# A change to a kernel

A Trainium2 kernel in raw Bass. Each change is traced through the code before it is run; then its result is given, and at the end why.

## The inputs

From the reference program:

~~~python
D_MODEL = 1024
BATCH = 1
SEQ = 256
DEPTH = 1
NORM_EPS = 1e-5
ATT_HEAD_DIM = 128
ATT_HEADS_PER_GROUP = 4
DILATED_GROUPS = ((128, 1), (512, 4), (2048, 16))
N_ATT_GROUPS = len(DILATED_GROUPS)
N_ATT_HEADS = N_ATT_GROUPS * ATT_HEADS_PER_GROUP
ATT_OUT_WIDTH = ATT_HEADS_PER_GROUP * ATT_HEAD_DIM
REL_BUCKETS = 32
REL_MAX_DIST = 2048
RET_HEADS = 4
RET_DK = 128
RET_DV = 256
RET_CHUNK = 128
ROPE_BASE = 10000.0
PROJ_SPLITS = (
    N_ATT_HEADS * ATT_HEAD_DIM, N_ATT_HEADS * ATT_HEAD_DIM, N_ATT_HEADS * ATT_HEAD_DIM,
    RET_HEADS * RET_DK, RET_HEADS * RET_DK,
    RET_HEADS * RET_DV, RET_HEADS * RET_DV,
    D_MODEL, D_MODEL,
)
PROJ_WIDTH = sum(PROJ_SPLITS)
PROJ_OFFSETS = tuple(int(v) for v in np.cumsum(PROJ_SPLITS)[:-1])
N_EXPERTS = 32
TOP_K = 4
D_EXPERT = 1024
SWIGLU_LIMIT = 7.0
SWIGLU_ALPHA = 1.702
MOE_BLOCK = 256
kernel_name = "hybrid_dilated_retention_moe_block"
_drawn_inputs = setup_inputs
def setup_inputs(seed: int = 0) -> dict:
    key = jax.random.key(seed)
    ks = jax.random.split(key, 16)
    D = D_MODEL
    nrm = jax.random.normal
    ret_w = RET_HEADS * RET_DV
    return {
        "x": nrm(ks[0], (BATCH, SEQ, D), jnp.float32),
        "norm_mix_g": 1.0 + 0.02 * nrm(ks[1], (DEPTH, D), jnp.float32),
        "w_in": nrm(ks[2], (DEPTH, D, PROJ_WIDTH), jnp.float32) * D ** -0.5,
        "rel_bias": 0.5 * nrm(ks[3], (REL_BUCKETS, N_ATT_HEADS), jnp.float32),
        "w_att_branch": nrm(ks[4], (DEPTH, ATT_OUT_WIDTH, D), jnp.float32) * ATT_OUT_WIDTH ** -0.5,
        "w_ret_branch": nrm(ks[5], (DEPTH, ret_w, D), jnp.float32) * ret_w ** -0.5,
        "w_out": nrm(ks[6], (DEPTH, D, D), jnp.float32) * D ** -0.5,
        "norm_ffn_g": 1.0 + 0.02 * nrm(ks[7], (DEPTH, D), jnp.float32),
        "w_router": nrm(ks[8], (DEPTH, D, N_EXPERTS), jnp.float32) * D ** -0.5,
        "b_router": 0.01 * nrm(ks[9], (DEPTH, N_EXPERTS), jnp.float32),
        "w1": nrm(ks[10], (DEPTH, N_EXPERTS, D, 2 * D_EXPERT), jnp.float32) * D ** -0.5,
        "b1": 0.01 * nrm(ks[11], (DEPTH, N_EXPERTS, 2 * D_EXPERT), jnp.float32),
        "w2": nrm(ks[12], (DEPTH, N_EXPERTS, D_EXPERT, D), jnp.float32) * D_EXPERT ** -0.5,
        "b2": 0.01 * nrm(ks[13], (DEPTH, N_EXPERTS, D), jnp.float32),
        "norm_final_g": 1.0 + 0.02 * nrm(ks[14], (D,), jnp.float32),
    }
def setup_inputs(seed=0):
    import zlib
    import numpy as np
    out = dict(_drawn_inputs(seed))
    spreads = {}
    factors = {'b1': 8.0, 'b2': 8.0, 'norm_final_g': 2.874}
    for name, (base, spread) in spreads.items():
        noise = np.random.default_rng([zlib.crc32(name.encode()), seed]).standard_normal(out[name].shape)
        drawn = base * np.exp(spread * noise) if base else spread * noise
        out[name] = jnp.asarray(drawn.astype(out[name].dtype))
    for name, factor in factors.items():
        out[name] = (out[name] * factor).astype(out[name].dtype)
    return out
~~~

## The kernel

This version passes the check below. Parts that the changes do not touch are left out, as marked.

~~~python
from contextlib import ExitStack
import numpy as np
import concourse.bass as bass
from concourse import mybir
ALU = mybir.AluOpType
ACT = mybir.ActivationFunctionType
AX = mybir.AxisListType
F32 = mybir.dt.float32
BF16 = mybir.dt.bfloat16
I32 = mybir.dt.int32
U32 = mybir.dt.uint32
P = 128
D = 1024
T = 256
KC = D // P
TT = T // P
EPS = 1e-5
HALF = 512
SLOTS = 4
GROUPS = 3
N_ATT_HEADS = SLOTS * GROUPS
WINDOWS = ((128, 1), (512, 4), (2048, 16))
ATT_SCALE = 128.0 ** -0.5
REL_BUCKETS, REL_MAX_DIST = 32, 2048
MASKED = -1.0e30
RH = 4
DV = 256
N_EXP = 32
TOP_K = 4
F = 1024
CAP = 64
FQ = F // P
LIMIT = 7.0
ALPHA = 1.702
MAX_EXTRA = 16
GROUP_COLS = [0, 512, 1024, 1536, 2048, 2560, 4608, 5120,
              3072, 3584, 4096, 5632, 6144, 6656, 7168,
              7680, 8192, 8704, 9216]
N_GROUPS = len(GROUP_COLS)
QK_GROUPS = 8
W_BUFS = 4
def host_constants():
    f = np.float32
    p = np.arange(P)
    t = np.arange(T)
    ident = np.eye(P, dtype=f)
    rot = np.zeros((P, P), f)
    rot[p[1::2], p[0::2]] = -1.0
    rot[p[0::2], p[1::2]] = 1.0
    inv = (f(10000.0) ** (-np.arange(0, P, 2, dtype=f) / f(P))).astype(f)
    ang = (t.astype(f)[:, None] * inv[None]).astype(f)
    cos = np.repeat(np.cos(ang).T, 2, axis=0).astype(f)
    sin = np.repeat(np.sin(ang).T, 2, axis=0).astype(f)
    log_g = np.log(1.0 - 2.0 ** (-5.0 - np.arange(RH)))
    dist = t[None, :] - p[:, None]
    decay = np.where(dist[:, None] >= 0, np.exp(np.maximum(dist, 0)[:, None] * log_g[None, :, None]), 0.0)
    decay = (decay * P ** -0.5).astype(f).reshape(P, RH * T)
    before = (p[:, None] < p[None, :]).astype(f)
    ones = np.ones((P, P), f)
    slot = np.tile(np.arange(CAP, dtype=f), (P, 2))
    first_row = np.zeros((P, CAP), f)
    first_row[0] = 1.0
    early = np.concatenate([rot, cos, sin, ident[::-1]], axis=1)
    lasting = np.concatenate([ident, before, ones, slot, first_row], axis=1)
    d = 255 - np.arange(384)
    exact = REL_BUCKETS // 2
    large = exact + (np.log(np.maximum(d, 1).astype(f) / f(exact)) / f(np.log(REL_MAX_DIST / exact))
                     * f(REL_BUCKETS - exact)).astype(np.int32)
    bucket = np.where(d < exact, np.maximum(d, 0), np.minimum(large, REL_BUCKETS - 1))
    onehot = (np.arange(REL_BUCKETS)[:, None] == bucket[None]).astype(f)
    mask = np.zeros((N_ATT_HEADS, 384), f)
    for g, (window, dilation) in enumerate(WINDOWS):
        seen = (d >= 0) & (d % dilation == 0) & (d <= window)
        mask[g * SLOTS:(g + 1) * SLOTS] = np.where(seen, 0.0, MASKED)
    item = np.tile((P - np.arange(P, dtype=f)), (1, 1))
    e_of = np.tile(np.arange(N_EXP, dtype=f), (P, 1))
    return {"c_early": early, "c_lasting": lasting, "c_decay": decay, "c_onehot": onehot,
            "c_mask": mask, "c_item": item, "c_expert": e_of}
def hybrid_block_kernel(nc, x_in, g_mix, w_in, rel_bias, w_att, w_ret, w_out, g_ffn, w_router, b_router,
                        w1, b1, w2, b2, g_final, c_early, c_lasting, c_decay, c_onehot, c_mask, c_item,
                        c_expert, out):
    with ExitStack() as ctx:
        def sb(name, shape, dt=F32):
            return ctx.enter_context(nc.sbuf_tensor(name, shape, dt))
        def sem(name):
            return ctx.enter_context(nc.semaphore(name))
        ps = ctx.enter_context(nc.psum_tensor("ps", [P, 8, HALF], F32))
        psf = ps[:, :, :].rearrange("p b n -> p (b n)")
        def bank(b, n=1):
            return psf[:, b * HALF:(b + n) * HALF]
        w1_ring = sb("w1_ring", [P, KC, 2 * F])
        w2_ring = sb("w2_ring", [P, FQ, D])
        w1_flat = w1_ring[:, :, :].rearrange("p k n -> p (k n)")
        w2_flat = w2_ring[:, :, :].rearrange("p k n -> p (k n)")
        win = [w1_flat[:, b * KC * HALF:(b + 1) * KC * HALF].rearrange("p (k n) -> p k n", k=KC)
               for b in range(W_BUFS)]
        xb = sb("xb", [P, TT, D])
        A_QK = sb("A_QK", [P, 8192 + 2048])
        A_W = sb("A_W", [P, 8192])
        A_PT = sb("A_PT", [P, 2304])
        gr = sb("gr", [P, TT, D])
        attT = sb("attT", [P, SLOTS, T])
        gain = sb("gain", [P, D])
# ... lines 104 to 122 left out
        watt = A_QK[:, 6144:10240].rearrange("p (c n) -> p c n", c=4)
        vA = A_W[:, 0:3072].rearrange("p (t n) -> p t n", t=TT)
        vR = A_W[:, 3072:5120].rearrange("p (t n) -> p t n", t=TT)
        hT = A_W[:, 5120:7168].rearrange("p (k t) -> p k t", k=KC)
        wout = A_W[:, 0:8192].rearrange("p (k n) -> p k n", k=KC)
        rel_sb = A_W[0:REL_BUCKETS, 7168:7168 + N_ATT_HEADS]
        onehot_sb = A_W[0:REL_BUCKETS, 7200:7584]
# ... lines 130 to 150 left out
        XT = A_W[:, 2048:2560].rearrange("p (k s) -> p k s", k=KC)
# ... lines 152 to 165 left out
        scratch = nc.dram_tensor("bias_scratch", (N_ATT_HEADS, 384), F32, kind="Internal").ap()
# ... lines 167 to 174 left out
        s_x = [sem(f"x_loaded{t}") for t in range(TT)]
# ... lines 176 to 182 left out
        s_toep = sem("bias_tiles_loaded")
        s_flip = sem("bias_tiles_turned")
        s_flipe = sem("bias_tiles_stored")
        s_win = [sem(f"w_in_loaded{b}") for b in range(W_BUFS)]
        s_watt = sem("w_att_loaded")
        s_wret = sem("w_ret_loaded")
        s_wouta = sem("w_out_head_loaded")
# ... lines 190 to 194 left out
        s_ms = sem("mean_squares")
        s_h = sem("normed")
        s_ht = sem("normed_transposed")
        s_hte = sem("normed_transposed_stored")
        s_tabp = sem("bias_table_multiplied")
        s_tabd = sem("bias_table_ready")
        s_proj = sem("projection_done")
        s_proje = sem("projection_stored")
        s_rotm = sem("rotated_pairs")
        s_rotd = sem("rotary_done")
# ... lines 205 to 263 left out
        main, extra = Steps("main"), Steps("extra")
        def load_w1(sp, s, e, k):
            sp.dma_start(w1_ring[:, k, :], w1[bass.ds(e, 1), k * P:(k + 1) * P, :].rearrange("e p n -> p (e n)"))\
                .then_inc(s.w1[k], 16)
        def load_w2(sp, s, e, j):
            src = w2[bass.ds(e, 1), 2 * j * P:(2 * j + 2) * P, :].rearrange("e (q p) n -> p (e q) n", p=P)
            sp.dma_start(w2_ring[:, 2 * j:2 * j + 2, :], src).then_inc(s.w2[j], 16)
        def load_b1(sp, s, e):
            sp.dma_start(b1_row[0:1, :], b1[bass.ds(e, 1), :]).then_inc(s.b1, 16)
        def load_b2(sp, s, e):
            sp.dma_start(b2_row[0:1, :], b2[bass.ds(e, 1), :]).then_inc(s.b2, 16)
        block = ctx.enter_context(nc.Block())
        @block.sync
        def _(sp):
            for t in range(TT):
                sp.dma_start(xb[:, t, :], x_in[t * P:(t + 1) * P, :]).then_inc(s_x[t], 16)
            sp.dma_start(gain[:, :], bass.AP(g_mix.tensor, 0, [[0, P], [1, D]])).then_inc(s_gain, 16)
            sp.dma_start(lasting[:, :], c_lasting).then_inc(s_last, 16)
            def load_win(g):
                if g >= W_BUFS:
                    sp.wait_ge(s_proj, g - W_BUFS + 1)
                for half in range(2):
                    src = w_in[half * HALF:(half + 1) * HALF, GROUP_COLS[g]:GROUP_COLS[g] + HALF]
                    sp.dma_start(win[g % W_BUFS][:, 4 * half:4 * half + 4, :],
                                 src.rearrange("(k p) n -> p k n", p=P)).then_inc(s_win[g % W_BUFS], 16)
            for g in range(18):
                load_win(g)
                if g == 0:
                    sp.dma_start(rel_sb, rel_bias).then_inc(s_biasin, 16)
                    sp.dma_start(onehot_sb, c_onehot).then_inc(s_biasin, 16)
                    sp.dma_start(mask_sb, c_mask).then_inc(s_biasin, 16)
                    sp.dma_start(early, c_early).then_inc(s_early, 16)
                if g == W_BUFS:
                    for t in range(TT):
                        sp.dma_start(xb[:, t, :], x_in[t * P:(t + 1) * P, :]).then_inc(s_x[t], 16)
            sp.wait_ge(s_rs, RH)
            sp.dma_start(watt, w_att.rearrange("(k p) n -> p k n", p=P)).then_inc(s_watt, 16)
            sp.wait_ge(s_ro, TT)
            for half in range(2):
                sp.dma_start(wret[:, 4 * half:4 * half + 4, :],
                             w_ret[half * HALF:(half + 1) * HALF, :].rearrange("(k p) n -> p k n", p=P))\
                    .then_inc(s_wret, 16)
            load_win(18)
            sp.dma_start(wout[:, 0:5, :], w_out[0:5 * P, :].rearrange("(k p) n -> p k n", p=P)).then_inc(s_wouta, 16)
            for k in range(KC):
                if k < 2:
                    sp.wait_ge(s_proj, 17)
                elif k < 4:
                    sp.wait_ge(s_proj, 18)
                elif k < 6:
                    sp.wait_ge(s_proj, 19)
                load_w1(sp, main, 0, k)
            sp.dma_start(wout[:, 5:8, :], w_out[5 * P:D, :].rearrange("(k p) n -> p k n", p=P)).then_inc(s_woutb, 16)
            sp.wait_ge(s_br, 4)
            for j in range(FQ // 2):
                load_w2(sp, main, 0, j)
            sp.wait_ge(s_zero, 2)
# ... lines 321 to 352 left out
        def _(pool):
            pool.wait_ge(s_tabd, 1)
            pool.dma_start(scratch, tab_sb).then_inc(s_tab, 16)
            pool.wait_ge(s_tab, 16)
            pool.dma_start(toep_up.rearrange("p (h c) -> p h c", h=N_ATT_HEADS),
                           bass.AP(scratch.tensor, 0, [[1, P], [384, N_ATT_HEADS], [1, T]])).then_inc(s_toep, 16)
            pool.wait_ge(s_last, 16)
            pool.tensor_copy(before_bf[:, :], lasting[:, P:2 * P]).then_inc(s_bf, 1)
            pool.tensor_copy(ones_bf[:, :], lasting[:, 2 * P:3 * P]).then_inc(s_bf, 1)
            pool.memset(zeros_bf[:, :], 0.0).then_inc(s_bf, 1)
            pool.wait_ge(s_wo, TT)
            pool.memset(b1_row, 0.0).then_inc(s_zero, 1)
            pool.memset(b2_row, 0.0).then_inc(s_zero, 1)
            pool.memset(sc_w, 0.0).then_inc(main.swe, 1)
            pool.memset(y_sb, 0.0).then_inc(main.ye, 1)
        @block.scalar
        def _(act):
            def store_projection(g):
                b = 2 * (g % 2)
                act.wait_ge(s_proj, g + 1)
                if g < 8:
                    act.activation(A_QK[:, g * 1024:(g + 1) * 1024], bank(b, 2), ACT.Copy).then_inc(s_proje, 1)
                elif g < 11:
                    act.activation(vA[:, :, (g - 8) * HALF:(g - 7) * HALF], ps[:, b:b + 2, :], ACT.Copy).then_inc(s_proje, 1)
                elif g < 13:
                    act.activation(vR[:, :, (g - 11) * HALF:(g - 10) * HALF], ps[:, b:b + 2, :], ACT.Copy).then_inc(s_proje, 1)
                elif g < 15:
                    if g == 13:
                        act.wait_ge(s_pt, SLOTS * GROUPS)
                    act.activation(gr[:, :, (g - 13) * HALF:(g - 12) * HALF], ps[:, b:b + 2, :], ACT.Silu).then_inc(s_proje, 1)
                else:
                    to = (gateA, gateR)[(g - 15) // 2][:, 4 * ((g - 15) % 2):4 * ((g - 15) % 2) + 4, :]
                    act.activation(to.rearrange("p c t -> p (c t)"), bank(b, 2), ACT.Sigmoid).then_inc(s_proje, 1)
            for t in range(TT):
                act.wait_ge(s_x[t], 16)
                if t:
                    act.wait_ge(s_sq, t)
                act.activation(gr[:, 0, :], xb[:, t, :], ACT.Square, accum_out=ssq[:, t:t + 1]).then_inc(s_sq, 1)
            act.wait_ge(s_ms, 1)
            act.activation(rstd, rstd, ACT.Sqrt).then_inc(s_root, 1)
            act.wait_ge(s_h, TT)
            act.dma_start(gain[:, :], bass.AP(g_ffn.tensor, 0, [[0, P], [1, D]])).then_inc(s_gain, 16)
            store_projection(0)
            act.dma_start(decay, c_decay.rearrange("p (h i) -> p h i", h=RH)).then_inc(s_decay, 16)
            act.dma_start(wr_sb[:, :, :], w_router.rearrange("(k p) e -> p k e", p=P)).then_inc(s_small, 16)
            act.dma_start(br_sb[:, :], bass.AP(b_router.tensor, 0, [[0, P], [1, N_EXP]])).then_inc(s_small, 16)
            act.dma_start(item_sb[:, :], c_item).then_inc(s_small, 16)
            act.dma_start(expert_sb[:, :], c_expert).then_inc(s_small, 16)
            with nc.allow_non_contiguous_dma(reason="1024 words, off the critical path"):
                act.dma_start(g_col[:, :], g_ffn.rearrange("(k p) -> p k", p=P)).then_inc(s_small, 16)
            for g in range(1, 5):
                store_projection(g)
            for n in range(6):
                act.wait_ge(s_flip, n + 1)
                act.activation(toep[:, 2 * n:2 * n + 2, :].rearrange("p h c -> p (h c)"), bank(4 + n % 4), ACT.Copy)\
                    .then_inc(s_flipe, 1)
            def exps(s):
                act.wait_ge(s_max, s + 1)
                act.activation(probs[:, s % 2, :, 0:P], probs[:, s % 2, :, 0:P], ACT.Exp,
                               bias=negmax[:, 2 * s:2 * s + 1], accum_out=denom[:, 2 * s:2 * s + 1]).then_inc(s_exp, 1)
                act.activation(probs[:, s % 2, :, P:384], probs[:, s % 2, :, P:384], ACT.Exp,
                               bias=negmax[:, 2 * s + 1:2 * s + 2],
                               accum_out=denom[:, 2 * s + 1:2 * s + 2]).then_inc(s_exp, 1)
            def store_pt(s):
                for g in range(GROUPS):
                    act.wait_ge(s_pt, GROUPS * s + g + 1)
                    if s >= 2:
                        act.wait_ge(s_pv, s - 1)
                    act.activation(ptb[:, s % 2, g, :], ps[:, 4 + g, 0:384], ACT.Copy).then_inc(s_pte, 1)
            for g in range(5, 10):
                store_projection(g)
            exps(0)
            for s in range(SLOTS):
                store_projection(10 + s)
                store_pt(s)
                if s + 1 < SLOTS:
                    exps(s + 1)
            store_projection(14)
            act.wait_ge(s_rv, 1)
            act.activation(rrstd, rrstd, ACT.Sqrt).then_inc(s_rr, 1)
            store_projection(15)
            store_projection(16)
            for b in range(4):
                act.wait_ge(s_rt, b + 1)
                act.activation(retT[:, 2 * b:2 * b + 2, :].rearrange("p c t -> p (c t)"), bank(4 + b), ACT.Copy)\
                    .then_inc(s_rte, 1)
            store_projection(17)
            store_projection(18)
            for t in range(TT):
                act.wait_ge(s_x2, t + 1)
                if t:
                    act.wait_ge(s_sq, TT + t)
                act.activation(junk, xb[:, t, :], ACT.Square, accum_out=ssq[:, t:t + 1]).then_inc(s_sq, 1)
            act.wait_ge(s_ms, 2)
            act.activation(rstd, rstd, ACT.Sqrt).then_inc(s_root, 1)
            for n in range(3):
                for t in range(TT):
                    if n:
                        act.wait_ge(s_rest, TT * (n - 1) + t + 1)
                    else:
                        act.wait_ge(s_h, TT + t + 1)
                    act.activation(xs[:, n, t, :], rest[:, t, :] if n else xn[:, t, :], ACT.Copy).then_inc(s_split, 1)
            for t in range(TT):
                act.wait_ge(s_tk, t + 1)
                act.activation(top[:, t * 64 + 16:t * 64 + 20], top[:, t * 64:t * 64 + 4], ACT.Exp,
                               bias=top[:, t * 64 + 24:t * 64 + 25],
                               accum_out=top[:, t * 64 + 25:t * 64 + 26]).then_inc(s_tke, 1)
            act.wait_ge(s_h, 2 * TT)
            act.dma_start(gain[:, :], bass.AP(g_final.tensor, 0, [[0, P], [1, D]])).then_inc(s_gain, 16)
            def store_x(s, i):
                act.wait_ge(s.gathered, i + 1)
                act.activation(XT.rearrange("p k s -> p (k s)"), bank(6), ACT.Copy).then_inc(s.x, 1)
            def sigmoid(s, i):
                act.wait_ge(s.g, i + 1)
                act.activation(sg, gl, ACT.Sigmoid, scale=ALPHA).then_inc(s.sig, 1)
            def store_act_low(s, i):
                act.wait_ge(s.at, i * 2 + 1)
                act.activation(actT[:, 0:256], ps[:, 6, 0:256], ACT.Copy).then_inc(s.at_lo, 1)
# ... lines 471 to 482 left out
            for t in range(TT):
                act.wait_ge(s_x2, TT + t + 1)
                if t:
                    act.wait_ge(s_sq, 2 * TT + t)
                act.activation(junk, xb[:, t, :], ACT.Square, accum_out=ssq[:, t:t + 1]).then_inc(s_sq, 1)
            act.wait_ge(s_ms, 3)
            act.activation(rstd, rstd, ACT.Sqrt).then_inc(s_root, 1)
        @block.tensor
        def _(pe):
            def transposes(src, first_bank, done):
                for c in range(KC):
                    for t in range(TT):
                        o = (c % 2) * T + t * P
                        mm = pe.transpose(ps[:, first_bank + c // 2, o:o + P], src[:, t, c * P:(c + 1) * P], ident)
                    if c % 2:
                        mm.then_inc(done, 1)
            pe.wait_ge(s_last, 16)
            pe.wait_ge(s_h, TT)
            transposes(xb, 0, s_ht)
            def turn_bias_tiles():
                pe.wait_ge(s_early, 16)
                pe.wait_ge(s_toep, 16)
                for n in range(6):
                    if n >= 4:
                        pe.wait_ge(s_flipe, n - 3)
                    pe.matmul(bank(4 + n % 4), flip, toep_up[:, n * HALF:(n + 1) * HALF], start=True, stop=True)\
                        .then_inc(s_flip, 1)
            def project(g):
                w, b = win[g % W_BUFS], 2 * (g % 2)
                pe.wait_ge(s_win[g % W_BUFS], 32 * (g // W_BUFS + 1))
                if g == 0:
                    pe.wait_ge(s_hte, 4)
                elif g >= 2:
                    pe.wait_ge(s_proje, g - 1)
                if g < 8 or g >= 15:
                    for c in range(4):
                        for k in range(KC):
                            mm = pe.matmul(ps[:, b + c // 2, (c % 2) * T:(c % 2 + 1) * T], w[:, k, c * P:(c + 1) * P],
                                           hT[:, k, :], start=(k == 0), stop=(k == KC - 1))
                else:
                    for t in range(TT):
                        for k in range(KC):
                            mm = pe.matmul(bank(b + t), hT[:, k, t * P:(t + 1) * P], w[:, k, :],
                                           start=(k == 0), stop=(k == KC - 1))
                mm.then_inc(s_proj, 1)
            def rotate_pairs():
                pe.wait_ge(s_early, 16)
                pe.wait_ge(s_proje, 8)
                pe.wait_ge(s_flipe, 6)
                for i in range(2):
                    for h in range(RH):
                        mm = pe.matmul(psf[:, 4 * HALF + (4 * i + h) * T:4 * HALF + (4 * i + h + 1) * T], rot,
                                       qk[:, 6 + i, h, :], start=True, stop=True)
                    mm.then_inc(s_rotm, 1)
            def scores(s):
                if s == 0:
                    pe.wait_ge(s_rotd, 3)
                else:
                    pe.wait_ge(s_pte, GROUPS * s)
                for g in range(GROUPS):
                    pe.matmul(psf[:, 4 * HALF + g * T:4 * HALF + (g + 1) * T], qk[:, g, s, P:T], qk[:, 3 + g, s, :],
                              start=True, stop=True)
                for g in range(GROUPS):
                    mm = pe.matmul(ps[:, 6, g * P:(g + 1) * P], qk[:, g, s, 0:P], qk[:, 3 + g, s, 0:P],
                                   start=True, stop=True)
                mm.then_inc(s_sc, 1)
            def transpose_probs(s):
                pe.wait_ge(s_diag, 2 * (s + 1))
                for g in range(GROUPS):
                    for n, (tile, k) in enumerate(((0, 0), (1, 0), (1, 1))):
                        mm = pe.matmul(ps[:, 4 + g, n * P:(n + 1) * P], probs[:, s % 2, g, (tile + k) * P:(tile + k + 1) * P],
                                       diag[:, 2 * s + tile, :], start=True, stop=True)
                    mm.then_inc(s_pt, 1)
# ... lines 556 to 569 left out
            def ret_scores():
                pe.wait_ge(s_rotd, 4)
                pe.wait_ge(s_pte, GROUPS * SLOTS)
                for h in range(RH):
                    if h == 3:
                        pe.wait_ge(s_pve, 3)
                    pe.matmul(ps[:, 4 + h, 0:T], qk[:, 7, h, 0:P], qk[:, 6, h, :], start=True, stop=True)
                    pe.matmul(ps[:, 4 + h, T:384], qk[:, 7, h, P:T], qk[:, 6, h, P:T], start=True, stop=True)\
                        .then_inc(s_rs, 1)
            def ret_out():
                pe.wait_ge(s_rse, RH)
                pe.wait_ge(s_proje, 13)
                for t in range(TT):
                    if t == 1:
                        pe.wait_ge(s_pve, 4)
                    for h in range(RH):
                        o = psf[:, (4 + 2 * t) * HALF + h * DV:(4 + 2 * t) * HALF + (h + 1) * DV]
                        mm = pe.matmul(o, st[:, h, t * P:(t + 1) * P], vR[:, 0, h * DV:(h + 1) * DV],
                                       start=True, stop=(t == 0))
                        if t == 1:
                            mm = pe.matmul(o, st[:, h, T:384], vR[:, 1, h * DV:(h + 1) * DV], start=False, stop=True)
                    mm.then_inc(s_ro, 1)
# ... lines 592 to 612 left out
            ret_out()
            project(15)
            project(16)
            pe.wait_ge(s_rg, 2)
            transposes(gr, 4, s_rt)
            project(17)
            project(18)
            pe.wait_ge(s_watt, 16)
            pe.wait_ge(s_pve, SLOTS)
# ... lines 622 to 666 left out
            def gather(s, i):
                pe.wait_ge(s.slots, i + 1)
                for k in range(KC):
                    for part in range(3):
                        for t in range(TT):
                            mm = pe.matmul(ps[:, 6, k * CAP:(k + 1) * CAP], xs[:, part, t, k * P:(k + 1) * P],
                                           s_one[:, t, :], start=(part == 0 and t == 0), stop=(part == 2 and t == 1))
                mm.then_inc(s.gathered, 1)
# ... lines 675 to 688 left out
            def transpose_act(s, i):
                pe.wait_ge(s.act, i + 1)
                for j in range(4):
                    mm = pe.transpose(ps[:, 6 + j // 2, (j % 2) * P:(j % 2 + 1) * P], act_sb[:, j * P:(j + 1) * P], ident)
                    if j % 2:
                        mm.then_inc(s.at, 1)
# ... lines 695 to 710 left out
            def transpose_slots(s, i):
                pe.wait_ge(s.wslots, i + 1)
                pe.wait_ge(s.at_lo, i + 1)
                for t in range(TT):
                    mm = pe.transpose(ps[:, 6, t * P:(t + 1) * P], s_w[:, t, :], ident)
                mm.then_inc(s.sw, 1)
            def scatter(s, i):
                pe.wait_ge(s.ye, i + 1)
                pe.wait_ge(s.swe, i + 1)
                for t in range(TT):
                    for c in range(2):
                        mm = pe.matmul(bank(2 * t + c), sc_w[:, c, t * P:(t + 1) * P], y_sb, start=False, stop=True,
                                       skip_group_check=True)
                mm.then_inc(s_scattered, 1)
# ... lines 725 to 749 left out
        def _(dve):
            chain = [0]
            def link(ins):
                chain[0] += 1
                ins.then_inc(s_dve, 1)
                dve.wait_ge(s_dve, chain[0])
            def root_mean_square(n):
                dve.wait_ge(s_sq, n * TT)
                dve.tensor_scalar(rstd, ssq, 1.0 / D, EPS, ALU.mult, ALU.add).then_inc(s_ms, 1)
                dve.wait_ge(s_root, n)
                link(dve.reciprocal(rstd, rstd))
            root_mean_square(1)
            dve.wait_ge(s_gain, 16)
            for t in range(TT):
                dve.scalar_tensor_tensor(xb[:, t, :], xb[:, t, :], rstd[:, t:t + 1], gain[:, :],
                                         ALU.mult, ALU.mult).then_inc(s_h, 1)
            for b in range(4):
                dve.wait_ge(s_ht, b + 1)
                dve.tensor_copy(hT[:, 2 * b:2 * b + 2, :].rearrange("p c t -> p (c t)"), bank(b)).then_inc(s_hte, 1)
            dve.wait_ge(s_tabp, 1)
            dve.tensor_tensor(tab_sb, ps[0:N_ATT_HEADS, 7, 0:384], mask_sb, ALU.add).then_inc(s_tabd, 1)
            dve.wait_ge(s_small, 80)
            for k in range(KC):
                dve.tensor_scalar(wr_sb[:, k, :], wr_sb[:, k, :], g_col[:, k:k + 1], None, ALU.mult).then_inc(s_wr, 1)
            cos4 = cosT.rearrange("p (a t) -> p a t", a=1).broadcast_to([P, 4, T])
            sin4 = sinT.rearrange("p (a t) -> p a t", a=1).broadcast_to([P, 4, T])
            rt4 = rtmp.rearrange("p (a t) -> p a t", a=4)
            for i in range(2):
# ... lines 778 to 781 left out
                dve.wait_ge(s_rotd, 2 * i + 1)
                dve.tensor_tensor(qk[:, 6 + i, :, :], qk[:, 6 + i, :, :], rt4, ALU.add).then_inc(s_rotd, 1)
                dve.wait_ge(s_rotd, 2 * i + 2)
            dve.wait_ge(s_flipe, 6)
            def store_scores(s):
                dve.wait_ge(s_sc, s + 1)
                if s >= 2:
                    dve.wait_ge(s_pt, GROUPS * (s - 1))
                p3 = psf[:, 4 * HALF:4 * HALF + GROUPS * T].rearrange("p (g k) -> p g k", g=GROUPS)
                p2 = ps[:, 6, 0:GROUPS * P].rearrange("p (g k) -> p g k", g=GROUPS)
                heads = toep[:, s:N_ATT_HEADS:SLOTS, :]
                b = s % 2
                dve.scalar_tensor_tensor(probs[:, b, :, P:384], p3, ATT_SCALE, heads, ALU.mult, ALU.add)
                link(dve.scalar_tensor_tensor(probs[:, b, :, 0:P], p2, ATT_SCALE, heads[:, :, P:T], ALU.mult, ALU.add))
                dve.tensor_reduce(maxes[:, 2 * s:2 * s + 1], probs[:, b, :, 0:P], AX.XY, ALU.max)
                link(dve.tensor_reduce(maxes[:, 2 * s + 1:2 * s + 2], probs[:, b, :, P:384], AX.XY, ALU.max))
                dve.tensor_scalar(negmax[:, 2 * s:2 * s + 2], maxes[:, 2 * s:2 * s + 2], -1.0, None, ALU.mult)\
                    .then_inc(s_max, 1)
            def softmax_scales(s):
                dve.wait_ge(s_exp, 2 * s + 2)
                link(dve.reciprocal(rden[:, 2 * s:2 * s + 2], denom[:, 2 * s:2 * s + 2]))
                for t in range(TT):
                    dve.tensor_scalar(diag[:, 2 * s + t, :], ident, rden[:, 2 * s + t:2 * s + t + 1], None, ALU.mult)\
                        .then_inc(s_diag, 1)
            def store_att(s):
                dve.wait_ge(s_pv, s + 1)
                dve.tensor_copy(attT[:, s, :], ps[:, 7, 0:T]).then_inc(s_pve, 1)
# ... lines 809 to 811 left out
                    store_att(s - 2)
                store_scores(s)
                softmax_scales(s)
            store_att(2)
            dve.wait_ge(s_decay, 16)
            for h in range(RH):
                dve.wait_ge(s_rs, h + 1)
                dve.tensor_tensor(st[:, h, 0:T], ps[:, 4 + h, 0:T], decay[:, h, :], ALU.mult)
                dve.tensor_tensor(st[:, h, T:384], ps[:, 4 + h, T:384], decay[:, h, 0:P], ALU.mult).then_inc(s_rse, 1)
            store_att(3)
            def ret_head(t, h):
                return psf[:, (4 + 2 * t) * HALF + h * DV:(4 + 2 * t) * HALF + (h + 1) * DV]
            for t in range(TT):
# ... lines 825 to 829 left out
                last = dve.bn_aggr(mv[:, n, :], bns[:, n, :])
            link(last)
            dve.tensor_scalar(rrstd, mv[:, :, 1], EPS, None, ALU.add).then_inc(s_rv, 1)
            dve.wait_ge(s_rr, 1)
            link(dve.reciprocal(rrstd, rrstd))
            dve.wait_ge(s_proje, 15)
            for t in range(TT):
# ... lines 837 to 843 left out
                    last = dve.scalar_tensor_tensor(gr[:, t, h * DV:(h + 1) * DV], ret_head(t, h), mv[:, n, 0:1],
                                                    gr[:, t, h * DV:(h + 1) * DV], ALU.subtract, ALU.mult)
                last.then_inc(s_rg, 1)
            for j in range(4):
                dve.wait_ge(s_br, j + 1)
                dve.wait_ge(s_proje, 18 + j // 2)
                b = 2 * ((j + 1) % 2)
# ... lines 851 to 856 left out
            for t in range(TT):
                dve.wait_ge(s_x[t], 32)
                dve.wait_ge(s_wo, t + 1)
                dve.tensor_tensor(xb[:, t, :], xb[:, t, :], bank(4 + 2 * t, 2), ALU.add).then_inc(s_x2, 1)
            for b in range(4):
                dve.wait_ge(s_xt, b + 1)
                dve.tensor_copy(xT[:, 2 * b:2 * b + 2, :].rearrange("p c t -> p (c t)"), bank(b)).then_inc(s_xte, 1)
            root_mean_square(2)
            dve.wait_ge(s_gain, 32)
# ... lines 866 to 910 left out
            def slots(s, i, col):
                for t in range(TT):
                    last = dve.tensor_scalar(s_one[:, t, :], slot_ids[:, 0:CAP], posm[:, t, bass.ds(col, 1)], None,
                                             ALU.is_equal)
                last.then_inc(s.slots, 1)
# ... lines 916 to 958 left out
            def gated_slots(s, i, col):
                for t in range(TT):
                    last = dve.tensor_scalar(s_w[:, t, :], slot_ids, posm[:, t, bass.ds(col, 1)],
                                             gates[:, t, bass.ds(col, 1)], ALU.is_equal, ALU.mult)
                last.then_inc(s.wslots, 1)
            def activate(s, i):
                dve.wait_ge(s.w1_used, i * KC + KC)
                dve.tensor_scalar(gl, bank(4), LIMIT, None, ALU.min).then_inc(s.g, 1)
                dve.tensor_scalar(ul, bank(5), LIMIT, -LIMIT, ALU.min, ALU.max).then_inc(s.chain, 1)
                dve.wait_ge(s.chain, i * 2 + 1)
                dve.wait_ge(s.g, i + 1)
                dve.scalar_tensor_tensor(ul, ul, 1.0, gl, ALU.add, ALU.mult).then_inc(s.chain, 1)
                dve.wait_ge(s.chain, i * 2 + 2)
                dve.wait_ge(s.sig, i + 1)
                dve.tensor_tensor(act_sb, ul, sg, ALU.mult).then_inc(s.act, 1)
            def store_act_high(s, i):
                dve.wait_ge(s.at, i * 2 + 2)
                dve.tensor_copy(actT[:, 256:512], ps[:, 7, 0:256]).then_inc(s.at_hi, 1)
            def store_y(s, i):
                dve.wait_ge(s.w2_used, i * (FQ // 2) + FQ // 2)
                dve.tensor_copy(y_sb, bank(7)).then_inc(s.ye, 1)
            def store_scatter(s, i):
                dve.wait_ge(s.sw, i + 1)
                dve.tensor_copy(sc_w[0:CAP, 0, :], ps[0:CAP, 6, 0:T])
                dve.tensor_copy(sc_w[CAP:P, 1, :], ps[CAP:P, 6, 0:T]).then_inc(s.swe, 1)
# ... lines 984 to 1011 left out
_INS = ["x", "norm_mix_g", "w_in", "rel_bias", "w_att_branch", "w_ret_branch", "w_out", "norm_ffn_g",
        "w_router", "b_router", "w1", "b1", "w2", "b2", "norm_final_g"]
def kernel(**inputs):
# ... lines 1015 to 1020 left out
    def declare(name, a):
        arrays[name] = a
        args.append(nc.dram_tensor(name, a.shape, _mybir.dt.from_np(a.dtype), kind="ExternalInput").ap())
# ... lines 1024 to 1030 left out
    args.append(nc.dram_tensor("out_0", (T, D), F32, kind="ExternalOutput").ap())
# ... lines 1032 to 1035 left out
~~~

## The check

Each version is built for the chip and then run in the instruction-level simulator with its race detector on. The run must end, and the outputs must be finite and agree with the reference within bounds. A version can fail by a data race, a semaphore race, a deadlock, NaN or inf, wrong values, a read of memory that it has not written, or a refusal by the build. The simulator fills memory that was never written with NaN and refuses most reads of bytes that still belong to an earlier tile. The race detector takes semaphore waits and drains, with what follows from them, as order. Queue order serves between TensorE's matmuls and transposes, except in the row-tile case below; on another engine it does not order a compute instruction's write after an earlier compute instruction's read, whatever the distance. It also counts as data races, when nothing orders them, two engines on one PSUM bank and 32-partition quadrant, reads included; two matmuls from different row tiles of one tiling mode into one bank and quadrant; and two Pool instructions in which different Q7 cores both read or both write the same 16 partitions, the cores being counted from each operand's start partition. A wait on an engine's compute instruction covers its earlier compute instructions. Most reads of SBUF or PSUM bytes last written under another tensor's name are refused, padding included.

## Change 1, to the kernel above

~~~diff
--- before.py
+++ after.py
@@ -6,6 +6,7 @@
 ACT = mybir.ActivationFunctionType
 AX = mybir.AxisListType
 F32 = mybir.dt.float32
+F32R = mybir.dt.float32r
 BF16 = mybir.dt.bfloat16
 I32 = mybir.dt.int32
 U32 = mybir.dt.uint32
@@ -38,7 +39,9 @@
               7680, 8192, 8704, 9216]
 N_GROUPS = len(GROUP_COLS)
 QK_GROUPS = 8
-W_BUFS = 4
+W_BUFS = 2
+UNITS = 4
+LAST_UNIT = N_GROUPS * UNITS
 def host_constants():
     f = np.float32
     p = np.arange(P)
@@ -89,14 +92,18 @@
         def bank(b, n=1):
             return psf[:, b * HALF:(b + n) * HALF]
         w1_ring = sb("w1_ring", [P, KC, 2 * F])
+        w1_ring_end = nc.sbuf_base
         w2_ring = sb("w2_ring", [P, FQ, D])
         w1_flat = w1_ring[:, :, :].rearrange("p k n -> p (k n)")
         w2_flat = w2_ring[:, :, :].rearrange("p k n -> p (k n)")
         win = [w1_flat[:, b * KC * HALF:(b + 1) * KC * HALF].rearrange("p (k n) -> p k n", k=KC)
                for b in range(W_BUFS)]
+        w_parts = nc.alloc_sbuf_tensor_at("w_parts", [P, UNITS, 2, 2, HALF], F32R, offset=w1_ring_end - 4 * UNITS * 4 * HALF)
         xb = sb("xb", [P, TT, D])
+        hT_lo = nc.alloc_sbuf_tensor_at("hT_lo", [P, KC, T], F32R, offset=nc.sbuf_base - 4 * TT * D)
         A_QK = sb("A_QK", [P, 8192 + 2048])
         A_W = sb("A_W", [P, 8192])
+        hT_hi = nc.alloc_sbuf_tensor_at("hT_hi", [P, KC, T], F32R, offset=nc.sbuf_base - 4 * 8192 + 4 * 5120)
         A_PT = sb("A_PT", [P, 2304])
         gr = sb("gr", [P, TT, D])
         attT = sb("attT", [P, SLOTS, T])
@@ -123,7 +130,6 @@
         watt = A_QK[:, 6144:10240].rearrange("p (c n) -> p c n", c=4)
         vA = A_W[:, 0:3072].rearrange("p (t n) -> p t n", t=TT)
         vR = A_W[:, 3072:5120].rearrange("p (t n) -> p t n", t=TT)
-        hT = A_W[:, 5120:7168].rearrange("p (k t) -> p k t", k=KC)
         wout = A_W[:, 0:8192].rearrange("p (k n) -> p k n", k=KC)
         rel_sb = A_W[0:REL_BUCKETS, 7168:7168 + N_ATT_HEADS]
         onehot_sb = A_W[0:REL_BUCKETS, 7200:7584]
@@ -183,7 +189,10 @@
         s_toep = sem("bias_tiles_loaded")
         s_flip = sem("bias_tiles_turned")
         s_flipe = sem("bias_tiles_stored")
-        s_win = [sem(f"w_in_loaded{b}") for b in range(W_BUFS)]
+        s_win = [[sem(f"w_in_loaded{b}_{half}") for half in range(2)] for b in range(W_BUFS)]
+        s_wh = sem("w_in_high_parts")
+        s_wl = sem("w_in_low_parts")
+        s_wu = sem("w_in_units_used")
         s_watt = sem("w_att_loaded")
         s_wret = sem("w_ret_loaded")
         s_wouta = sem("w_out_head_loaded")
@@ -195,10 +204,10 @@
         s_ms = sem("mean_squares")
         s_h = sem("normed")
         s_ht = sem("normed_transposed")
-        s_hte = sem("normed_transposed_stored")
+        s_hte = sem("normed_transposed_high")
+        s_htl = sem("normed_transposed_low")
         s_tabp = sem("bias_table_multiplied")
         s_tabd = sem("bias_table_ready")
-        s_proj = sem("projection_done")
         s_proje = sem("projection_stored")
         s_rotm = sem("rotated_pairs")
         s_rotd = sem("rotary_done")
@@ -272,6 +281,9 @@
             sp.dma_start(b1_row[0:1, :], b1[bass.ds(e, 1), :]).then_inc(s.b1, 16)
         def load_b2(sp, s, e):
             sp.dma_start(b2_row[0:1, :], b2[bass.ds(e, 1), :]).then_inc(s.b2, 16)
+        def unit_views(u):
+            raw = win[u // UNITS % W_BUFS][:, 2 * (u % UNITS):2 * (u % UNITS) + 2, :]
+            return raw, w_parts[:, u % UNITS, 0], w_parts[:, u % UNITS, 1]
         block = ctx.enter_context(nc.Block())
         @block.sync
         def _(sp):
@@ -281,23 +293,21 @@
             sp.dma_start(lasting[:, :], c_lasting).then_inc(s_last, 16)
             def load_win(g):
                 if g >= W_BUFS:
-                    sp.wait_ge(s_proj, g - W_BUFS + 1)
+                    sp.wait_ge(s_wl, UNITS * (g - W_BUFS + 1))
                 for half in range(2):
                     src = w_in[half * HALF:(half + 1) * HALF, GROUP_COLS[g]:GROUP_COLS[g] + HALF]
                     sp.dma_start(win[g % W_BUFS][:, 4 * half:4 * half + 4, :],
-                                 src.rearrange("(k p) n -> p k n", p=P)).then_inc(s_win[g % W_BUFS], 16)
-            for g in range(18):
+                                 src.rearrange("(k p) n -> p k n", p=P)).then_inc(s_win[g % W_BUFS][half], 16)
+            for g in range(17):
                 load_win(g)
                 if g == 0:
                     sp.dma_start(rel_sb, rel_bias).then_inc(s_biasin, 16)
                     sp.dma_start(onehot_sb, c_onehot).then_inc(s_biasin, 16)
                     sp.dma_start(mask_sb, c_mask).then_inc(s_biasin, 16)
                     sp.dma_start(early, c_early).then_inc(s_early, 16)
-                if g == W_BUFS:
-                    for t in range(TT):
-                        sp.dma_start(xb[:, t, :], x_in[t * P:(t + 1) * P, :]).then_inc(s_x[t], 16)
             sp.wait_ge(s_rs, RH)
             sp.dma_start(watt, w_att.rearrange("(k p) n -> p k n", p=P)).then_inc(s_watt, 16)
+            load_win(17)
             sp.wait_ge(s_ro, TT)
             for half in range(2):
                 sp.dma_start(wret[:, 4 * half:4 * half + 4, :],
@@ -305,15 +315,18 @@
                     .then_inc(s_wret, 16)
             load_win(18)
             sp.dma_start(wout[:, 0:5, :], w_out[0:5 * P, :].rearrange("(k p) n -> p k n", p=P)).then_inc(s_wouta, 16)
-            for k in range(KC):
-                if k < 2:
-                    sp.wait_ge(s_proj, 17)
-                elif k < 4:
-                    sp.wait_ge(s_proj, 18)
-                elif k < 6:
-                    sp.wait_ge(s_proj, 19)
+            sp.wait_ge(s_wl, UNITS * 18)
+            for k in (2, 3):
                 load_w1(sp, main, 0, k)
+            sp.wait_ge(s_wl, LAST_UNIT)
+            for k in (0, 1):
+                load_w1(sp, main, 0, k)
+            sp.wait_ge(s_wu, LAST_UNIT)
+            for t in range(TT):
+                sp.dma_start(xb[:, t, :], x_in[t * P:(t + 1) * P, :]).then_inc(s_x[t], 16)
             sp.dma_start(wout[:, 5:8, :], w_out[5 * P:D, :].rearrange("(k p) n -> p k n", p=P)).then_inc(s_woutb, 16)
+            for k in range(4, KC):
+                load_w1(sp, main, 0, k)
             sp.wait_ge(s_br, 4)
             for j in range(FQ // 2):
                 load_w2(sp, main, 0, j)
@@ -369,7 +382,7 @@
         def _(act):
             def store_projection(g):
                 b = 2 * (g % 2)
-                act.wait_ge(s_proj, g + 1)
+                act.wait_ge(s_wu, UNITS * (g + 1))
                 if g < 8:
                     act.activation(A_QK[:, g * 1024:(g + 1) * 1024], bank(b, 2), ACT.Copy).then_inc(s_proje, 1)
                 elif g < 11:
@@ -383,6 +396,17 @@
                 else:
                     to = (gateA, gateR)[(g - 15) // 2][:, 4 * ((g - 15) % 2):4 * ((g - 15) % 2) + 4, :]
                     act.activation(to.rearrange("p c t -> p (c t)"), bank(b, 2), ACT.Sigmoid).then_inc(s_proje, 1)
+            def high(u):
+                raw, hi, _ = unit_views(u)
+                act.wait_ge(s_win[u // UNITS % W_BUFS][u % UNITS // 2], 16 * (u // UNITS // W_BUFS + 1))
+                if u >= UNITS:
+                    act.wait_ge(s_wu, u - UNITS + 1)
+                act.activation(hi, raw, ACT.Copy).then_inc(s_wh, 1)
+            def store_and_split(g):
+                for u in range(UNITS - 1):
+                    high(UNITS * (g + 1) + u)
+                store_projection(g)
+                high(UNITS * (g + 1) + UNITS - 1)
             for t in range(TT):
                 act.wait_ge(s_x[t], 16)
                 if t:
@@ -390,9 +414,13 @@
                 act.activation(gr[:, 0, :], xb[:, t, :], ACT.Square, accum_out=ssq[:, t:t + 1]).then_inc(s_sq, 1)
             act.wait_ge(s_ms, 1)
             act.activation(rstd, rstd, ACT.Sqrt).then_inc(s_root, 1)
-            act.wait_ge(s_h, TT)
+            for b in range(4):
+                high(b)
+                act.wait_ge(s_ht, b + 1)
+                act.activation(hT_hi[:, 2 * b:2 * b + 2, :].rearrange("p c t -> p (c t)"), bank(b), ACT.Copy)\
+                    .then_inc(s_hte, 1)
             act.dma_start(gain[:, :], bass.AP(g_ffn.tensor, 0, [[0, P], [1, D]])).then_inc(s_gain, 16)
-            store_projection(0)
+            store_and_split(0)
             act.dma_start(decay, c_decay.rearrange("p (h i) -> p h i", h=RH)).then_inc(s_decay, 16)
             act.dma_start(wr_sb[:, :, :], w_router.rearrange("(k p) e -> p k e", p=P)).then_inc(s_small, 16)
             act.dma_start(br_sb[:, :], bass.AP(b_router.tensor, 0, [[0, P], [1, N_EXP]])).then_inc(s_small, 16)
@@ -401,7 +429,7 @@
             with nc.allow_non_contiguous_dma(reason="1024 words, off the critical path"):
                 act.dma_start(g_col[:, :], g_ffn.rearrange("(k p) -> p k", p=P)).then_inc(s_small, 16)
             for g in range(1, 5):
-                store_projection(g)
+                store_and_split(g)
             for n in range(6):
                 act.wait_ge(s_flip, n + 1)
                 act.activation(toep[:, 2 * n:2 * n + 2, :].rearrange("p h c -> p (h c)"), bank(4 + n % 4), ACT.Copy)\
@@ -420,23 +448,23 @@
                         act.wait_ge(s_pv, s - 1)
                     act.activation(ptb[:, s % 2, g, :], ps[:, 4 + g, 0:384], ACT.Copy).then_inc(s_pte, 1)
             for g in range(5, 10):
-                store_projection(g)
+                store_and_split(g)
             exps(0)
             for s in range(SLOTS):
-                store_projection(10 + s)
+                store_and_split(10 + s)
                 store_pt(s)
                 if s + 1 < SLOTS:
                     exps(s + 1)
-            store_projection(14)
+            store_and_split(14)
             act.wait_ge(s_rv, 1)
             act.activation(rrstd, rrstd, ACT.Sqrt).then_inc(s_rr, 1)
-            store_projection(15)
-            store_projection(16)
+            store_and_split(15)
+            store_and_split(16)
+            store_and_split(17)
             for b in range(4):
                 act.wait_ge(s_rt, b + 1)
                 act.activation(retT[:, 2 * b:2 * b + 2, :].rearrange("p c t -> p (c t)"), bank(4 + b), ACT.Copy)\
                     .then_inc(s_rte, 1)
-            store_projection(17)
             store_projection(18)
             for t in range(TT):
                 act.wait_ge(s_x2, t + 1)
@@ -508,23 +536,33 @@
                     pe.matmul(bank(4 + n % 4), flip, toep_up[:, n * HALF:(n + 1) * HALF], start=True, stop=True)\
                         .then_inc(s_flip, 1)
             def project(g):
-                w, b = win[g % W_BUFS], 2 * (g % 2)
-                pe.wait_ge(s_win[g % W_BUFS], 32 * (g // W_BUFS + 1))
-                if g == 0:
-                    pe.wait_ge(s_hte, 4)
-                elif g >= 2:
+                b = 2 * (g % 2)
+                if g >= 2:
                     pe.wait_ge(s_proje, g - 1)
-                if g < 8 or g >= 15:
-                    for c in range(4):
-                        for k in range(KC):
-                            mm = pe.matmul(ps[:, b + c // 2, (c % 2) * T:(c % 2 + 1) * T], w[:, k, c * P:(c + 1) * P],
-                                           hT[:, k, :], start=(k == 0), stop=(k == KC - 1))
-                else:
-                    for t in range(TT):
-                        for k in range(KC):
-                            mm = pe.matmul(bank(b + t), hT[:, k, t * P:(t + 1) * P], w[:, k, :],
-                                           start=(k == 0), stop=(k == KC - 1))
-                mm.then_inc(s_proj, 1)
+                for u in range(UNITS):
+                    pe.wait_ge(s_wl, UNITS * g + u + 1)
+                    if g == 0:
+                        pe.wait_ge(s_hte, u + 1)
+                        pe.wait_ge(s_htl, u + 1)
+                    for kk in range(2):
+                        k = 2 * u + kk
+                        first, last = k == 0, k == KC - 1
+                        hi, lo = w_parts[:, u, 0, kk, :], w_parts[:, u, 1, kk, :]
+                        if g < 8 or g >= 15:
+                            for c in range(4):
+                                o = ps[:, b + c // 2, (c % 2) * T:(c % 2 + 1) * T]
+                                wh, wl = hi[:, c * P:(c + 1) * P], lo[:, c * P:(c + 1) * P]
+                                pe.matmul(o, wh, hT_hi[:, k, :], start=first and c % 2 == 0, stop=False,
+                                          skip_group_check=True)
+                                pe.matmul(o, wh, hT_lo[:, k, :], start=False, stop=False, skip_group_check=True)
+                                mm = pe.matmul(o, wl, hT_hi[:, k, :], start=False, stop=last, skip_group_check=True)
+                        else:
+                            for t in range(TT):
+                                hh, hl = hT_hi[:, k, t * P:(t + 1) * P], hT_lo[:, k, t * P:(t + 1) * P]
+                                pe.matmul(bank(b + t), hh, hi, start=first, stop=False)
+                                pe.matmul(bank(b + t), hh, lo, start=False, stop=False)
+                                mm = pe.matmul(bank(b + t), hl, hi, start=False, stop=last)
+                    mm.then_inc(s_wu, 1)
             def rotate_pairs():
                 pe.wait_ge(s_early, 16)
                 pe.wait_ge(s_proje, 8)
@@ -613,9 +651,9 @@
             ret_out()
             project(15)
             project(16)
+            project(17)
             pe.wait_ge(s_rg, 2)
             transposes(gr, 4, s_rt)
-            project(17)
             project(18)
             pe.wait_ge(s_watt, 16)
             pe.wait_ge(s_pve, SLOTS)
@@ -758,19 +796,35 @@
                 dve.tensor_scalar(rstd, ssq, 1.0 / D, EPS, ALU.mult, ALU.add).then_inc(s_ms, 1)
                 dve.wait_ge(s_root, n)
                 link(dve.reciprocal(rstd, rstd))
+            def low(u):
+                raw, hi, lo = unit_views(u)
+                dve.wait_ge(s_wh, u + 1)
+                dve.tensor_tensor(lo, raw, hi.bitcast(F32), ALU.subtract).then_inc(s_wl, 1)
             root_mean_square(1)
             dve.wait_ge(s_gain, 16)
             for t in range(TT):
                 dve.scalar_tensor_tensor(xb[:, t, :], xb[:, t, :], rstd[:, t:t + 1], gain[:, :],
                                          ALU.mult, ALU.mult).then_inc(s_h, 1)
+            dve.wait_ge(s_ht, 4)
             for b in range(4):
-                dve.wait_ge(s_ht, b + 1)
-                dve.tensor_copy(hT[:, 2 * b:2 * b + 2, :].rearrange("p c t -> p (c t)"), bank(b)).then_inc(s_hte, 1)
+                low(b)
+                dve.wait_ge(s_hte, b + 1)
+                h2 = slice(2 * b, 2 * b + 2)
+                dve.tensor_tensor(hT_lo[:, h2, :].rearrange("p c t -> p (c t)"), bank(b),
+                                  hT_hi[:, h2, :].rearrange("p c t -> p (c t)").bitcast(F32), ALU.subtract)\
+                    .then_inc(s_htl, 1)
+            for u in range(3):
+                low(UNITS + u)
             dve.wait_ge(s_tabp, 1)
             dve.tensor_tensor(tab_sb, ps[0:N_ATT_HEADS, 7, 0:384], mask_sb, ALU.add).then_inc(s_tabd, 1)
+            low(UNITS + 3)
+            for u in range(2 * UNITS, 3 * UNITS):
+                low(u)
             dve.wait_ge(s_small, 80)
             for k in range(KC):
                 dve.tensor_scalar(wr_sb[:, k, :], wr_sb[:, k, :], g_col[:, k:k + 1], None, ALU.mult).then_inc(s_wr, 1)
+            for u in range(3 * UNITS, 10 * UNITS):
+                low(u)
             cos4 = cosT.rearrange("p (a t) -> p a t", a=1).broadcast_to([P, 4, T])
             sin4 = sinT.rearrange("p (a t) -> p a t", a=1).broadcast_to([P, 4, T])
             rt4 = rtmp.rearrange("p (a t) -> p a t", a=4)
@@ -782,6 +836,9 @@
                 dve.wait_ge(s_rotd, 2 * i + 1)
                 dve.tensor_tensor(qk[:, 6 + i, :, :], qk[:, 6 + i, :, :], rt4, ALU.add).then_inc(s_rotd, 1)
                 dve.wait_ge(s_rotd, 2 * i + 2)
+                low(10 * UNITS + i)
+            for u in range(2, UNITS):
+                low(10 * UNITS + u)
             dve.wait_ge(s_flipe, 6)
             def store_scores(s):
                 dve.wait_ge(s_sc, s + 1)
@@ -812,12 +869,16 @@
                     store_att(s - 2)
                 store_scores(s)
                 softmax_scales(s)
+                for u in range(UNITS):
+                    low((11 + s) * UNITS + u)
             store_att(2)
             dve.wait_ge(s_decay, 16)
             for h in range(RH):
                 dve.wait_ge(s_rs, h + 1)
                 dve.tensor_tensor(st[:, h, 0:T], ps[:, 4 + h, 0:T], decay[:, h, :], ALU.mult)
                 dve.tensor_tensor(st[:, h, T:384], ps[:, 4 + h, T:384], decay[:, h, 0:P], ALU.mult).then_inc(s_rse, 1)
+            for u in range(UNITS):
+                low(15 * UNITS + u)
             store_att(3)
             def ret_head(t, h):
                 return psf[:, (4 + 2 * t) * HALF + h * DV:(4 + 2 * t) * HALF + (h + 1) * DV]
@@ -830,6 +891,8 @@
                 last = dve.bn_aggr(mv[:, n, :], bns[:, n, :])
             link(last)
             dve.tensor_scalar(rrstd, mv[:, :, 1], EPS, None, ALU.add).then_inc(s_rv, 1)
+            low(16 * UNITS)
+            low(16 * UNITS + 1)
             dve.wait_ge(s_rr, 1)
             link(dve.reciprocal(rrstd, rrstd))
             dve.wait_ge(s_proje, 15)
@@ -844,6 +907,10 @@
                     last = dve.scalar_tensor_tensor(gr[:, t, h * DV:(h + 1) * DV], ret_head(t, h), mv[:, n, 0:1],
                                                     gr[:, t, h * DV:(h + 1) * DV], ALU.subtract, ALU.mult)
                 last.then_inc(s_rg, 1)
+                for u in range(2):
+                    low(16 * UNITS + 2 + 2 * t + u)
+            for u in range(17 * UNITS + 2, LAST_UNIT):
+                low(u)
             for j in range(4):
                 dve.wait_ge(s_br, j + 1)
                 dve.wait_ge(s_proje, 18 + j // 2)
~~~

### Trace

1. The hunks in order.
 - F32R is added; `W_BUFS` 4→2, `UNITS = 4`, `LAST_UNIT = 76`.
 - `w_parts` overlays the end of `w1_ring`, `hT_lo` overlays `xb`, and `hT_hi` overlays `A_W` words 5120:7168; `hT` is dropped.
 - `s_win` becomes one semaphore per buffer and half; `s_wh`, `s_wl`, `s_wu`, `s_htl` are new; `s_proj` is gone.
 - SP: `load_win` waits on `s_wl`; group 17 moves after `watt`; the `xb` reload moves to the end; the w1 loads are reordered.
 - ACT: `high`, `store_and_split`, and the copy of banks 0-3 into `hT_hi`; `act.wait_ge(s_h, TT)` is removed.
 - PE: `project` runs in four units with three products; `project(17)` moves before the gr transposes.
 - DVE: `low(u)` is spread over the stream; `hT_lo` is computed from banks 0-3.

2. Bytes of the overlays. `w1_ring` has 8*2048 = 16384 words. `w_parts` has 4*2*2*512 = 8192 words = 32768 bytes, and its offset is the ring end minus 4*4*4*512 = 32768. So it lies on words 8192..16383, which is w1 k = 4..7. `win[0]` is words 0..4095 (k = 0,1) and `win[1]` is 4096..8191 (k = 2,3). `hT_lo` is 8*256 = 2048 words, exactly `xb`. `hT_hi` starts at word 5120 of `A_W`, where `hT` was. Nothing overlaps live raw weights, if `nc.sbuf_base` is the end of the last allocation.

3. Are all 76 units split once and in order? ACT: high(0..3), then `store_and_split(g)` for g = 0..17 gives 4(g+1)..4(g+1)+3, ending at 75. DVE: 0..3, 4..6, 7, 8..11, 12..39, 40 and 41 inside the rotary loop, 42..43, 44..59 over the slots, 60..63, 64, 65, then 66,67 and 68,69, then range(70, 76). Both run 0..75 in order, so `s_wh >= u+1` and `s_wl` mean the intended unit.

4. Raw-buffer reuse. `load_win(2)` waits `s_wl >= 4`, so DVE has read all of group 0, and each low followed its high through `s_wh`. Middle trip, g = 9: `s_wl >= 32`, group 7. Last, g = 18: `s_wl >= 68`, group 16, the last user of `win[0]`. Load counts: unit 36 (g = 9) waits `s_win[1][0] >= 16*(9//2+1) = 80`, met by groups 1,3,5,7,9. Never two loads of one half in flight. Closed.

5. Reuse of `w_parts`. `high(u)` waits `s_wu >= u-3`, so PE finished unit u-4, and PE had waited for that unit's low, hence for DVE's read of hi. `low(u)` follows through `s_wh`. Closed.

6. Start-up in SBUF. Does `hT_lo` overwrite `xb` while the transposes read it? DVE has `dve.wait_ge(s_ht, 4)` before the loop; the last `s_ht` increment is on the last transpose of c = 7. Closed. Is the gain reload safe without `s_h`? ACT has passed `s_ht`, and PE had waited `s_h >= 2`; the order follows. Closed.

7. Start-up in PSUM. `transposes(xb, 0, s_ht)` puts chunks c = 0,1 in bank 0, 2,3 in bank 1, 4,5 in bank 2, 6,7 in bank 3. ACT reads bank(b) in trip b and raises `s_hte` to b+1. DVE reads bank(b) again in `dve.tensor_tensor(hT_lo..., bank(b), ...)` and raises `s_htl` to b+1. These two readers of one bank are ordered by `dve.wait_ge(s_hte, b + 1)`.
 What does PE wait for before it writes these banks? `project(0)` has `b = 0`. At u = 0 it waits `s_wl >= 1`, `s_hte >= 1`, `s_htl >= 1`. It then runs c = 0..3 with `o = ps[:, b + c // 2, ...]`: c = 0,1 write bank 0, and c = 2,3 write bank 1. At that point DVE has finished only bank 0. Its remaining work is `low(1)`, then the wait `s_hte >= 2`, then the read of bank 1.

8. Is there another edge that holds PE off bank 1? The old code had `pe.wait_ge(s_hte, 4)` at g = 0, covering all banks. The new wait for `s_hte`/`s_htl` >= 2 comes only at u = 1, after unit 0's c = 2 matmul (`start=True`) has been issued into bank 1. `if g >= 2: pe.wait_ge(s_proje, g - 1)` does not apply. `s_wl >= 1` is raised by low(0), before bank 0 is even subtracted. The PE call list is partly left out, but `s_htl` is new and its unchanged lines cannot wait on it. DVE's bank 1 read therefore has no order against PE's write of bank 1, all quadrants. The ACT read of bank 1 in trip 1 is likewise not covered by `s_hte >= 1`. The Trainium skill's PSUM page says two engines on one bank and quadrant at once raise a collision, and that the guard has to be by bank. Here also the same bytes are overwritten: chunks 2 and 3 of the normed input would be replaced by partial sums before being split.

9. Accumulation in `project`. For g < 8 the first product of c = 0 starts bank b and clears the whole bank's bits; c = 1 begins with `start=False` onto cleared bits and overwrites, then adds. The same holds for c = 2,3 in bank b+1. For g = 8..14 each t has its own bank. The flags are sound for later groups.

10. Does the interleaving deadlock? DVE waits `s_tabp` after low(6); low(6) needs only unit 2 of project(0). Tail: `project(17)` needs `s_wl` up to 72, lows 70,71 follow `s_rg`, and PE waits `s_rg` only after project(17); high(71) follows store 16, which needs `s_wu >= 68`. `load_win(17)` needs `s_rs` = 4 and `s_wl >= 64`. low(60..63) precede `store_att(3)`, which `ret_out` t = 1 needs; they need project(14). No cycle shows in printed lines; the positions of the slot steps among the projections are left out.

11. Late reloads. w1 k = 2,3 wait `s_wl >= 72` (group 17 in `win[1]`), k = 0,1 wait 76, and k = 4..7, the `xb` reload and the `wout` tail wait `s_wu >= 76`. Each covers its last reader. The residual add still waits `s_x[t] >= 32`. Closed.

12. Weighing. The one fault found is in the first unit of project(0): bank 1 is written behind a wait that covers only bank 0, while DVE's read of it is necessarily still to come or unordered. The missing order exists on every schedule and sits at the start of the kernel. Wrong values could follow, but the race detector meets the unordered accesses first. The forecast is a data race on PSUM bank 1.

Verdict before the run: it fails with a data race (chance of passing: 3 in 100).

### Result

The version failed with a data race.

~~~text
PsumBankConflict: PSUM bank conflict (core 0): PE WRITE(ps) and the earlier Activation READ(ps) both use PSUM bank 1, partitions 0-31, and nothing orders them: the earlier instruction is Activation instruction #7 and engine PE is only synchronized with Activation instructions through #5.
Prior Instruction I-407 : ACT Activation wait:S[normed_transposed]>=2 out=[dt.float32r@hT_hi_51_set+512:[[2048, 128], [1, 512]]] in=[dt.float32@ps_set+512:[[4096, 128], [1, 512]], 0, 1, 0] func=ActivationFunctionType.Copy  update:S[normed_transposed_high]++1
Current Instruction I-859 :  PE Matmult out=[dt.float32@ps_set+512:[[4096, 128], [1, 256]]] in=[dt.float32r@hT_hi_51_set:[[2048, 128], [1, 256]], dt.float32r@w_parts_49_set+256:[[8192, 128], [1, 128]]] start_tensor_calc=True stop_tensor_calc=False tile_size=(128, 128) tile_position=(0, 0) 
~~~

## Trying a fix

Step 8 found this, with bank 1 and both readers. The Activation's #7 is the `hT_hi` copy of trip 1 (I-407); `s_hte >= 1` reaches only #5, the trip 0 copy. I-859 is unit 0's c = 2 product. Both waits need at least 2.

~~~diff
--- before.py
+++ after.py
@@ -543,6 +543,6 @@
                     pe.wait_ge(s_wl, UNITS * g + u + 1)
                     if g == 0:
-                        pe.wait_ge(s_hte, u + 1)
-                        pe.wait_ge(s_htl, u + 1)
+                        pe.wait_ge(s_hte, max(u + 1, 2))
+                        pe.wait_ge(s_htl, max(u + 1, 2))
                     for kk in range(2):
                         k = 2 * u + kk
~~~

Unit 0 now starts after both readers have left banks 0 and 1; later units raise the counts to 4 before `project(1)` writes banks 2 and 3. `high(1)` and `low(1)` wait for nothing from PE, so no cycle arises. The remaining risk is a fault that the first one hid, above all from `project(17)` and its gate store now standing ahead of the `s_rg` wait, or from slot steps in left-out lines. A pass is more likely than not. Chance of passing: 76 in 100.

The patched version passed the check.

The pass confirms that the missing order on bank 1 was the only fault the check meets; the patched version was not run on a chip. The patch cures the fault. It gives up the overlap of unit 0 with the split of bank 1. "Both waits need at least 2" is false: DVE waits for `s_hte >= 2` before the subtraction that raises `s_htl` to 2, so raising the `s_htl` wait alone would also mend it.

## Why change 1 failed

The deciding rule is the check's: two engines on one PSUM bank and quadrant, reads included, need an order between them. The Trainium skill's PSUM page agrees. Before the change, `pe.wait_ge(s_hte, 4)` at g = 0 kept `project(0)` off all four transposed banks. A chip is exposed as well: by that page a collision raises an error and corrupts reads, and the matmul can overwrite chunks that DVE has yet to read (not run).

The trace in hindsight. The trace's forecast was right, for the real cause; steps 7 and 8 decided it. The trace put the DVE read of bank 1 first and the ACT read second; the message names the ACT read, which step 8 also gives. Step 7 goes too far with "At that point DVE has finished only bank 0": the wait for a count of at least 1 assures PE of bank 0 and does not tell how much further DVE has come. In the same way the overwriting of chunks 2 and 3 in step 8 can happen, but need not. Recounted, the 76 units, the waits for `s_wl >= 32` and 68, the 80 for unit 36, and the overlay of 8192 words all hold. Step 2 rested on the meaning of `nc.sbuf_base`, and step 10 on PE lines partly left out. The patched version keeps those overlays and the unit order, and changes only two wait counts, so its pass settles those doubts for the check.

To carry over. When one wait for a whole set of PSUM banks is split into waits per step, list every bank that each step writes and check that each engine still reading that bank is covered, since the step's output banks need not match the input chunk it waits for.
